# A change to a kernel

A Trainium2 kernel in raw Bass. Each change is traced through the code before it is run; then its result is given, and at the end why.

## The inputs

From the reference program:

~~~python
D_MODEL = 1024
BATCH = 1
SEQ = 256
DEPTH = 2
GRID_W = 64
Q_BLOCK = 128
EPS = 1e-6
MIN_FORGET = 1e-20
A_HEADS = 6
A_KV_HEADS = 2
A_GROUP = A_HEADS // A_KV_HEADS
A_HEAD_DIM = 64
A_AXIS_DIM = A_HEAD_DIM // 2
ROPE_THETA = 10000.0
A_WIDTH = A_HEADS * A_HEAD_DIM
A_KV_WIDTH = A_KV_HEADS * A_HEAD_DIM
B_HEADS = 4
B_HEAD_DIM = 48
B_V_DIM = 2 * B_HEAD_DIM
B_QK_WIDTH = B_HEADS * 2 * B_HEAD_DIM
B_WIDTH = B_HEADS * B_V_DIM
C_HEADS = 4
C_KEY_DIM = 64
C_VAL_DIM = 64
C_KEY_WIDTH = C_HEADS * C_KEY_DIM
C_VAL_WIDTH = C_HEADS * C_VAL_DIM
C_CHUNK = 16
D_MIX = A_WIDTH + B_WIDTH + C_VAL_WIDTH
IN_SPLITS = (A_WIDTH, A_KV_WIDTH, A_KV_WIDTH,
             B_QK_WIDTH, B_QK_WIDTH, B_WIDTH,
             C_KEY_WIDTH, C_KEY_WIDTH, C_KEY_WIDTH, C_VAL_WIDTH, C_VAL_WIDTH)
IN_COLS = A_WIDTH + 2 * A_KV_WIDTH + 2 * B_QK_WIDTH + B_WIDTH + 3 * C_KEY_WIDTH + 2 * C_VAL_WIDTH
D_FF = 2816
CONV_W = 3
HEAD_DIM = 64
D_MIX_2 = D_MODEL
D_FF_2 = 2752
NEG_INF = -1e30
def setup_inputs(seed=0):
    out = dict(first_inputs(seed))
    for name, value in second_inputs(seed + 1).items():
        if name != "x":
            out[name + "_2"] = value
    return out
def setup_inputs(seed=0):
    import zlib
    import numpy as np
    out = dict(_drawn_inputs(seed))
    spreads = {}
    factors = {'a_q_norm': 8.0,
     'a_k_norm': 8.0,
     'b_q_norm': 4.32,
     'b_k_norm': 4.499,
     'b_sub_norm': 4.035,
     'c_lb_logits': 3.246,
     'c_out_norm': 6.294,
     'conv_b': 3.641,
     'ev_conv_b_2': 4.69,
     'ev_ln_g_2': 3.803,
     'ev_ln_b_2': 22.419,
     'ev_q_norm_g_2': 8.0,
     'ev_k_norm_g_2': 8.0,
     'ev_sinks_2': 200.0,
     'od_q_norm_g_2': 8.0,
     'od_k_norm_g_2': 8.0,
     'od_pool_scale_2': 9.214}
    for name, (base, spread) in spreads.items():
        noise = np.random.default_rng([zlib.crc32(name.encode()), seed]).standard_normal(out[name].shape)
        drawn = base * np.exp(spread * noise) if base else spread * noise
        out[name] = __import__('jax').numpy.asarray(drawn.astype(out[name].dtype))
    for name, factor in factors.items():
        out[name] = (out[name] * factor).astype(out[name].dtype)
    return out
~~~

## The kernel

This version passes the check below. Parts that the changes do not touch are left out, as marked.

~~~python
import math
import numpy as np
P = 128
D = 1024
SEQ = 256
DC = D // P
FC = 22
KD = FC // 2
RING = 4
EPS = 1e-6
LOWEST = -3.0e38
PHASES = [("mix1", 0), ("ffn1", 0), ("mix1", 1), ("ffn1", 1), ("ffn2", 0), ("even", 0),
          ("ffn2", 1), ("ffn2", 2), ("odd", 0), ("ffn2", 3)]
IN_UNITS = {"mix1": 26, "even": 14, "odd": 16}
UNITS = {"mix1": 26 + 8, "even": 14 + 8, "odd": 16 + 8, "ffn1": 2 * FC + 16, "ffn2": 2 * FC - 1 + 16}
UP = {"ffn1": 2 * FC, "ffn2": 2 * FC - 1}
HALF = P // 2
M1_AQ, M1_AK, M1_AV, M1_CQ, M1_CF, M1_CB, M1_CG, M1_CV, M1_BV, M1_B = 0, 3, 4, 5, 7, 9, 11, 13, 15, 18
A_ORDER = [0, 3, 1, 4, 2, 5]
PRM = {}
def _prm_layout():
    at = 0
    for name, n in [("n1", 2 * 8), ("nf", 2 * 8), ("n2", 6 * 8), ("cw", 2 * 3 * FC), ("cb", 2 * FC), ("aq", 2), ("ak", 2),
                    ("bq", 2), ("bk", 2), ("lb", 4), ("ecw", 31 * 4), ("ecb", 4), ("lng", 4), ("lnb", 4),
                    ("eq", 1), ("ek", 1), ("oq", 1), ("ok", 1), ("ps", 4)]:
        PRM[name] = at
        at += n
    return at
NPRM = _prm_layout()
ROW_LAM, ROW_SUB, ROW_CON, ROW_SINK, NROW = 0, 384, 384 + 768, 384 + 768 + 512, 384 + 768 + 512 + 8
C_ID, C_PERM, C_ONE, C_BLK, C_COS, C_SIN, C_INV = 0, 128, 256, 384, 512, 768, 1024
NCONST = C_INV + 4 * 16
BIAS = {"mix1": 0, "even": 512, "odd": 1024}
NBIAS = {"mix1": 512, "even": 512, "odd": 1024}
LEVELS = [1, 2, 4, 8, 16, 32, 64]
# ... lines 36 to 43 left out
    row, col = t // 64, t % 64
    half = 16
# ... lines 46 to 66 left out
class Head:
    def __init__(self, rows, d, bias, v, vw, chunk, base, cnt=None, sink=None, h=0):
        self.rows, self.d, self.bias, self.v, self.vw = rows, d, bias, v, vw
        self.chunk, self.base, self.cnt, self.sink, self.h = chunk, base, cnt, sink, h
def build_program(nc, xin, wa, wb, prm_d, row_d, const_d, bias_d, mask_d, pw_d, out):
# ... lines 72 to 75 left out
    ACT, ALU, AX = mybir.ActivationFunctionType, mybir.AluOpType, mybir.AxisListType
    AP, ds = bass.AP, bass.ds
    NPH = len(PHASES)
    U0 = [sum(UNITS[k] for k, _ in PHASES[:n]) for n in range(NPH + 1)]
    NU = U0[-1]
# ... lines 81 to 85 left out
    def k_tiles(i):
        n = max(n for n in range(NPH) if U0[n] <= i)
        return KD if not is_mix[n] and i - U0[n] >= UP[PHASES[n][0]] else DC
    ctx = ExitStack()
    with ctx:
        def sb(name, shape, dt=f32, c=ctx):
            return c.enter_context(nc.sbuf_tensor(name, shape, dt))
        def sem(name):
            return ctx.enter_context(nc.semaphore(name))
# ... lines 95 to 108 left out
        sq = sb("sq", [P, 2 * SEQ])
# ... lines 110 to 113 left out
        gs = sb("gs", [P, 2, SEQ + 2])
# ... lines 115 to 131 left out
        at = sb("at", [P, 2, 4, SEQ])
        gb = [ctx.enter_context(nc.psum_tensor(f"gb{n}", [P, 512], f32)) for n in range(4)]
        mb = [ctx.enter_context(nc.psum_tensor(f"mb{n}", [P, 512], f32)) for n in range(4)]
# ... lines 135 to 144 left out
        ones = con[:, C_ONE:C_ONE + P]
        def yc(c, n=1):
            return y[:, c * SEQ:(c + n) * SEQ]
        def pair(ap):
            return ap.rearrange("p (a b) -> p a b", a=2)
        def mc(buf, c, n=1):
            return buf[:, c * SEQ:(c + n) * SEQ]
        def every_other(c):
            return view(y[:, c * SEQ:c * SEQ + 1], [[2 * SEQ, 4], [1, SEQ]])
        def col(name, n=0):
            return prm[:, PRM[name] + n:PRM[name] + n + 1]
        def view(ap, dims):
            return AP(ap.tensor, ap.offset, [list(ap.ap[0])] + dims)
        def level_bank(bank):
            return bank[:, :].rearrange("p (a b c) -> p a b c", a=2, b=2)
        def square_blocks(b):
            return view(at[:, 0, b, 0:1], [[2 * SEQ, 2], [4 * SEQ + P, 2], [1, P]])
        def cross_blocks(b):
            return view(at[:, 0, b, P:P + 1], [[2 * SEQ, 2], [4 * SEQ - P, 2], [1, P]])
        s_raw = [sem(f"raw_loaded{n}") for n in range(RING)]
        s_x0 = [sem(f"x_half_loaded{n}") for n in range(2)]
        s_prm, s_con, s_one, s_out = sem("params_loaded"), sem("consts_loaded"), sem("ones_loaded"), sem("out_written")
        s_sqx = sem("x_chunk_squared")
        s_hi, s_lo, s_pe = sem("w_hi_ready"), sem("w_lo_ready"), sem("unit_multiplied")
        s_y, s_xa, s_xo = sem("chunk_projected"), sem("x_high_half_added"), sem("x_updated")
        s_tap, s_c1, s_conv, s_gelu = sem("tap_ready"), sem("second_tap"), sem("conv_ready"), sem("gelu_ready")
        s_gu, s_guh, s_gul = sem("hidden_ready"), sem("hidden_hi_ready"), sem("hidden_lo_ready")
        s_acc, s_ss, s_lg = sem("squares_summed"), sem("x_sum_ready"), sem("x_log_ready")
# ... lines 173 to 177 left out
        s_eps, s_ini, s_inie = sem("eps_set"), sem("start_values"), sem("start_exps")
        NAMES = ("qk_squared qk_sums qk_log qk_rsd qk_normed v_transposed v_tokens scores maxima exps "
                 "probs probs_turned probsT attn_out mix_hi mix_lo").split()
        OWN = {"mix1": ("rotated roped attn_copied mix_psum mix_sbuf gate_sigs gates_ready k_packed level_scores diag_copied level_copied totals q_up k_up stats "
                        "stats_log stats_rsd c_copied").split(),
               "even": "sigmoids diagonals operands taps_multiplied convolved ln_operand ln_sum ln_log ln_rsd ln_out ln_sig".split(), "odd": ["mix_psum", "pooled"]}
        M = {n: {w: sem(f"{k}{l}_{w}") for w in NAMES + OWN[k]}
             for n, (k, l) in enumerate(PHASES) if k in IN_UNITS}
        def norm_gain(n):
            kind, l = PHASES[n]
            return {"mix1": ("n1", 8 * l), "ffn1": ("nf", 8 * l), "even": ("n2", 8), "odd": ("n2", 32),
                    "ffn2": ("n2", 8 * (0, 2, 3, 5)[l % 4])}[kind]
        def qk_groups(kind, l):
            if kind == "mix1":
                return ([(0, [("aq", l), ("aq", l)], 64), (2, [("aq", l), ("ak", l)], 64)] +
                        [(M1_B + 2 * h, [("bq", l), ("bk", l)], 48) for h in range(4)])
            if kind == "even":
                return [(9, [("ek", 0), ("eq", 0)], 64), (11, [("eq", 0), ("eq", 0)], 64), (13, [("eq", 0)], 64)]
            return [(4 + 2 * c, [("oq", 0), ("ok", 0)], 64) for c in range(4)]
        V_GROUPS = {"mix1": [(M1_AV, 1, 0), (M1_CG, 2, 768), (M1_CV, 2, 512), (M1_BV, 2, 128), (M1_BV + 2, 1, 384)],
                    "even": [(8, 1, 0)], "odd": [(0, 2, 0), (2, 2, 256)]}
        def heads(kind):
            if kind == "mix1":
                return ([Head([(M1_AQ + h % 3, M1_AK, 64 * (h // 3))], 64, None, 64 * (h // 3), 64, h % 3, 64 * (h // 3))
                         for h in A_ORDER] +
                        [Head([(M1_B + 2 * h, M1_B + 2 * h + 1, 0), (M1_B + 2 * h, M1_B + 2 * h + 1, 64)], 48,
                              -(2.0 ** (-2.0 * (h + 1))) * 48 ** 0.5, 128 + 96 * h, 96, None, 0, h=h) for h in range(4)])
            if kind == "even":
                return [Head([(10 + c, 9, 64 * g)], 64, 1.0, 64 * g, 64, 4 + c, 64 * g, sink=c + 4 * g)
                        for c in range(4) for g in range(2)]
            return [Head([(4 + 2 * (h // 2), 5 + 2 * (h // 2), 64 * (h % 2))], 64, 1.0, 64 * h, 64, h // 2, 64 * (h % 2), cnt=True)
                    for h in range(8)]
        OUT_CHUNKS = {"mix1": [0, 1, 2, 6, 7, 3, 4, 5], "even": [4, 5, 6, 0, 1, 2, 3, 7], "odd": [0, 4, 1, 5, 6, 2, 7, 3]}
        LATE = DC - 3
        SUM_AT = 2
        LATE_ROWS = DC - LATE
        ALL_DVE = 15
        B_BANKS = (gb[3], mb[3])
        SPLIT_BEHIND = {3: (LATE,), 7: (LATE + 1, LATE + 2)}
        ACT_SQUARES = (1, 3, 5, 6, 7)
        SQ0 = [DC + len(ACT_SQUARES) * sum(is_mix[:n - 1]) if n else 0 for n in range(NPH)]
        def row0(hs, t):
            return sum(len(h.rows) for h in hs[:t])
        NL = len(LEVELS)
        W = {"mix1": [(1, "sqr", 0), (3, "sum", 0), (3, "norm", 0), (3, "sqr", 1), (5, "sum", 1), (5, "norm", 1),
# ... lines 223 to 235 left out
                      (7, "conv", 9), (8, "taps", 3), (8, "conv", 10), (8, "diag", 4), (9, "turn", 0), (9, "convolved", 0),
                      (9, "conv", 11), (9, "diag", 5), (10, "diag", 6), (11, "sqr", 0), (11, "diag", 7), (12, "taps", 4),
                      (12, "sum", 0), (12, "norm", 0), (12, "sqr", 1), (13, "attn", 0), (13, "sum", 1), (13, "norm", 1),
                      (13, "sqr", 2), (13, "taps", 5), (14, "attn", 1), (14, "sum", 2), (14, "norm", 2), (14, "attn", 2),
                      (14, "taps", 6), (14, "attn", 3), (14, "taps", 7), (14, "attn", 4), (14, "convolved", 1),
                      (14, "attn", 5), (14, "ln", 0), (14, "ln", 1), (14, "attn", 6), (14, "ln", 2), (14, "attn", 7),
                      (14, "attn", 8), (14, "kout", 0), (14, "ln", 3), (14, "attn", 9), (14, "ln", 4),
                      (14, "kout", 1), (14, "attn", 10), (14, "ln", 5), (14, "ksplit", 0), (14, "attn", 11), (14, "ksplit", 1)],
             "odd": [(2, "turn", 0), (4, "turn", 1), (5, "sqr", 0), (6, "sum", 0), (6, "norm", 0), (7, "sqr", 1), (8, "sum", 1),
                     (8, "norm", 1), (8, "attn", 0), (9, "sqr", 2), (9, "attn", 1), (10, "sum", 2), (10, "norm", 2),
                     (10, "attn", 2), (11, "sqr", 3), (11, "attn", 3), (12, "sum", 3), (12, "norm", 3), (12, "attn", 4),
                     (13, "attn", 5), (14, "attn", 6), (14, "pool", 0), (15, "attn", 7), (15, "pool", 1), (16, "kout", 0),
                     (16, "attn", 8), (16, "pool", 2), (16, "attn", 9), (16, "kout", 1), (16, "pool", 3), (16, "ksplit", 0),
                     (16, "attn", 10), (16, "kout", 2), (16, "ksplit", 1), (16, "attn", 11), (16, "ksplit", 2)]}
        POST = [((384, 640, 64), [(mb[0], 6, 2)]), ((0, 384, 96), [(mb[1], 3, 2), (mb[3], 5, 1)])]
        def outputs(kind, what, t):
            if what == "attn":
                hs = heads(kind)
                return 1 if 4 <= t < len(hs) + 4 and hs[t - 4].chunk is not None and t % 2 == 1 else 0
            if what == "ln":
                return 4 if t == 4 else 0
            if what == "post":
                return len(POST[t][1])
            return {"pool": 1}.get(what, 0)
        def before(kind, what, t):
            n = 0
            for _, w, k in W[kind]:
                if (w, k) == (what, t):
                    return n
                n += outputs(kind, w, k)
        BIASED = {k: [hd.bias is not None for hd in heads(k) for _ in hd.rows] for k in W}
        MISC = mb[2]
        def sums_of(o):
            return gb[o % 4][:, o // 4 * SEQ:(o // 4 + 1) * SEQ]
        INIT_STEP = 8
        def bank_of(kind, u):
            if kind == "even":
                return u % 3
            return u % 4 if kind != "mix1" or u < 13 else u % 2
        def taps_of(part):
            return range(8 * part, min(31, 8 * part + 8))
        def freed_by(kind, u):
            return max([v + 1 for v in range(u) if bank_of(kind, v) == bank_of(kind, u)] + [0])
        def plan(kind, u):
            return [(what, t) for step, what, t in W[kind] if step == u]
        def row_owner(hs, r):
            return max(t for t in range(len(hs)) if row0(hs, t) <= r)
        def group_of(kind, l, c):
            return max(g for g, (c0, _, _) in enumerate(qk_groups(kind, l)) if c0 <= c)
        def placed(kind, what):
            return sum(w == what and g >= 0 for _, w, g in W[kind])
# ... lines 287 to 304 left out
            def load(i, slot, src, width):
                if not isinstance(i, int) or i >= RING:
                    sp.wait_ge(s_lo, i - (RING - 1))
                sp.dma_start(raw[:, slot, 0:width], src).then_inc(s_raw[slot], 16)
# ... lines 309 to 338 left out
        def _(pool):
            steps = [0]
            def link(ins):
                steps[0] += 1
                ins.then_inc(s_pch, 1)
                pool.wait_ge(s_pch, steps[0])
            nc.gpsimd.memset(gs[:, :, :], 0.0).then_inc(s_eps, 1)
            nc.gpsimd.memset(eps[:, :], EPS).then_inc(s_eps, 1)
            def norm(n):
                for c in range(DC):
                    pool.wait_ge(s_xo, DC * (n - 1) + c + 1)
                    xc = x[:, c * SEQ:(c + 1) * SEQ]
                    if c == 0:
                        link(nc.gpsimd.tensor_tensor(acc[:, :], xc, xc, ALU.mult))
                    else:
                        square = sq[:, 0:SEQ]
                        if is_mix[n - 1] and c in ACT_SQUARES:
                            pool.wait_ge(s_sqx, SQ0[n] + ACT_SQUARES.index(c) + 1)
                            square = mc(atf, c)
                        else:
                            link(nc.gpsimd.tensor_tensor(square, xc, xc, ALU.mult))
                        ins = nc.gpsimd.tensor_tensor(acc[:, :], acc[:, :], square, ALU.add)
                        if c < DC - 1:
                            link(ins)
                        else:
                            ins.then_inc(s_acc, 1)
            def square(m, n, g, group):
                c, gains, _ = group
                w = len(gains) * SEQ
                pool.wait_ge(s_y, Y0[n] + c + len(gains))
                if g >= 1:
                    pool.wait_ge(m["qk_normed"], g)
                nc.gpsimd.tensor_tensor(sq[:, 0:w], yc(c, len(gains)), yc(c, len(gains)), ALU.mult).then_inc(m["qk_squared"], 1)
            def key_level(m, b):
                w = LEVELS[b]
                src, dst, nblk = tt[b % 2], tt[(b + 1) % 2], SEQ // w
                step = src.shape[-1]
                pool.wait_ge(m["k_packed"], b + 1)
                if b == 0:
                    pool.wait_ge(m["gates_ready"], 1)
                    pool.wait_ge(m["level_scores"], 1)
                if b >= 1:
                    pool.wait_ge(m["totals"], b)
                for hp in range(2):
                    kv = view(kk[:, hp, 0, 0:1], [[2 * w, nblk // 2], [SEQ + w, 2], [1, w]])
                    tot = view(src[:, 3 * hp + 1, 1:2], [[2, nblk // 2], [step - 1, 2], [0, w]])
                    ins = nc.gpsimd.tensor_tensor(kv, kv, tot, ALU.mult)
                ins.then_inc(m["k_up"], 1)
                if b < NL - 1:
                    if b >= 1:
                        pool.wait_ge(m["q_up"], b)
                    pool.wait_ge(m["k_up"], b + 1)
                    nc.gpsimd.tensor_tensor(view(dst[:, 0, 0:1], [[dst.shape[-1], 6], [1, nblk // 2]]),
                                            view(src[:, 0, 0:1], [[step, 6], [2, nblk // 2]]),
                                            view(src[:, 0, 1:2], [[step, 6], [2, nblk // 2]]),
                                            ALU.mult).then_inc(m["totals"], 1)
            def pool_chunk(m, c, n):
                bufs = (qqf, kkf)
                pool.wait_ge(s_y, Y0[n] + 13 + c)
                if c == 0:
                    nc.gpsimd.memset(qqf[:, 0:8], 0.0)
                    nc.gpsimd.memset(kkf[:, 0:8], 0.0)
                link(nc.gpsimd.tensor_copy(qqf[:, 8:8 + SEQ], yc(12 + c)))
                for k in range(c + 1):
                    a, b = bufs[k % 2], bufs[(k + 1) % 2]
                    link(nc.gpsimd.tensor_tensor(b[:, 8:8 + SEQ], a[:, 8:8 + SEQ], a[:, 8 - 2 ** k:8 - 2 ** k + SEQ], ALU.add))
                p, sums = atf[:, c * SEQ:(c + 1) * SEQ], bufs[(c + 1) % 2]
                nc.gpsimd.tensor_tensor(p[:, 0:16], sums[:, 8:24], con[:, C_INV + 16 * c:C_INV + 16 * (c + 1)], ALU.mult)
                inv = con[:, C_INV + 16 * c + 15:C_INV + 16 * c + 16]
                link(nc.gpsimd.tensor_tensor(p[:, 16:SEQ], sums[:, 24:8 + SEQ], view(inv, [[0, SEQ - 16]]), ALU.mult))
                nc.gpsimd.tensor_tensor(p, p, yc(12 + c), ALU.subtract).then_inc(m["pooled"], 1)
            for n, (kind, l) in enumerate(PHASES):
                if n:
                    norm(n)
                if is_mix[n]:
                    for _, what, g in W[kind]:
                        if what == "sqr":
                            square(M[n], n, g, qk_groups(kind, l)[g])
                        elif what == "level" and g < NL:
                            key_level(M[n], g)
                        elif what == "pool":
                            pool_chunk(M[n], g, n)
                else:
                    F, G = F0[n], G0[n]
                    pool.wait_ge(s_rs, n + 1)
                    with pool.Fori(0, FC // 2) as it:
                        for j in range(2):
                            if kind == "ffn1":
                                pool.wait_ge(s_gelu, it * 2 + (G + j + 1))
                            else:
                                pool.wait_ge(s_tap, it * 2 + (F + j + 1))
                            nc.gpsimd.tensor_tensor(tap[:, j, :], tap[:, j, :], rstd[:, :], ALU.mult).then_inc(s_up, 1)
                            part = ds(it * (2 * SEQ) + j * SEQ, SEQ)
                            pool.wait_ge(s_guh, it * 2 + (F + j + 1))
                            nc.gpsimd.tensor_tensor(gul[:, part], gu[:, j, :], guh[:, part].bitcast(f32),
                                                    ALU.subtract).then_inc(s_gul, 1)
        @block.scalar
        def _(act):
            def split(i, slot, nt, loaded):
                act.wait_ge(s_raw[slot], loaded)
                if not isinstance(i, int) or i >= RING:
                    act.wait_ge(s_pe, i - (RING - 1))
                nc.scalar.activation(wh[:, slot, 0:nt * P], raw[:, slot, 0:nt * P], ACT.Copy).then_inc(s_hi, 1)
            def split_next(i):
                if i < NU:
                    split(i, i % RING, k_tiles(i), 16 * (i // RING + 1))
            def gain_hi(n, c):
                if n < NPH:
                    if n:
                        act.wait_ge(s_xo, c + (DC * (n - 1) + 1))
                    gain, g0 = norm_gain(n)
                    g = PRM[gain] + g0
                    if isinstance(c, int):
                        part, at0 = slice(c * SEQ, (c + 1) * SEQ), slice(g + c, g + c + 1)
                    else:
                        part, at0 = ds(c * SEQ, SEQ), ds(c + g, 1)
                    nc.scalar.activation(hh[:, part], x[:, part], ACT.Copy, scale=prm[:, at0]).then_inc(s_hh, 1)
            def square_x(n, c):
                if n < NPH and c in ACT_SQUARES:
                    nc.scalar.activation(mc(atf, c), x[:, c * SEQ:(c + 1) * SEQ], ACT.Square).then_inc(s_sqx, 1)
            def roots():
                nc.scalar.preload_act_table_set("natural_log_exp_and_others")
            def norm(n):
                if n == 0 or PHASES[n - 1][0] not in ("mix1", "odd"):
                    roots()
                act.wait_ge(s_ss, n + 1)
                nc.scalar.activation(rstd[:, :], MISC[:, 0:SEQ], ACT.Ln, bias=eps[:, 0:1], scale=1.0 / D).then_inc(s_lg, 1)
                act.wait_ge(s_lg, n + 1)
                nc.scalar.activation(rstd[:, :], rstd[:, :], ACT.Exp, scale=-0.5).then_inc(s_rs, 1)
            def softmax_exp(m, hs, t):
                h = hs[t]
                for k in range(len(h.rows)):
# ... lines 471 to 481 left out
                    if h.sink is not None:
                        for qt in range(2):
                            o = 2 * (r % 4) + qt
                            ins = nc.scalar.activation(small[:, 24 + o:25 + o], row[:, ROW_SINK + h.sink:ROW_SINK + h.sink + 1],
                                                       ACT.Exp, bias=small[:, o:o + 1])
                    ins.then_inc(m["exps"], 1)
            def pack_keys(m, v):
                w = LEVELS[v - 1]
# ... lines 490 to 495 left out
                for hp in range(2):
                    ins = nc.scalar.activation(kc[v % 2][:, hp, :].rearrange("p (a b c) -> p a b c", b=2, c=w),
                                               view(kk[:, hp, 0, 0:1], [[2 * w, SEQ // (2 * w)], [SEQ + w, 2], [1, w]]),
                                               ACT.Copy)
                ins.then_inc(m["k_packed"], 1)
            def attention(m, kind, hs, t):
                if 3 <= t < len(hs) + 3:
# ... lines 503 to 521 left out
            def do(what, g, m, n, kind, l):
                if what == "sum":
                    _, gains, d = qk_groups(kind, l)[g]
                    w = len(gains) * SEQ
                    act.wait_ge(m["qk_sums"], g + 1)
                    nc.scalar.activation(sq[:, 0:w], MISC[:, 0:w], ACT.Ln, bias=eps[:, 0:1], scale=1.0 / d).then_inc(m["qk_log"], 1)
                    act.wait_ge(m["qk_log"], g + 1)
                    nc.scalar.activation(sq[:, 0:w], sq[:, 0:w], ACT.Exp, scale=-0.5).then_inc(m["qk_rsd"], 1)
                elif what == "turn":
                    _, w, at0 = V_GROUPS[kind][g]
                    act.wait_ge(m["v_transposed"], g + 1)
                    nc.scalar.activation(tv[:, :, at0:at0 + w * P], pair(MISC[:, :])[:, :, 0:w * P], ACT.Copy).then_inc(m["v_tokens"], 1)
                elif what == "attn":
                    attention(m, kind, heads(kind), g)
                elif what == "gsig":
                    act.wait_ge(s_y, Y0[n] + M1_CG + 2)
                    nc.scalar.activation(atf[:, 0:8 * SEQ], yc(M1_CQ, 8), ACT.Sigmoid).then_inc(m["gate_sigs"], 1)
                    roots()
                elif what == "level":
# ... lines 541 to 616 left out
            def feed_forward(n, kind, l):
# ... lines 618 to 620 left out
                    def ahead(k):
                        if last:
                            split_next(i + k + RING)
                        else:
                            b = U + 2 * j + k + RING
                            split(it * 4 + b, b % RING, DC, it * 16 + 16 * (b // RING + 1))
# ... lines 627 to 667 left out
                def down(it, j, last):
                    b = U + UP[kind] + 2 * j + RING
                    for k in range(2):
                        if last:
                            split_next(it * 4 + b + k)
                            if k == 0:
                                gain_hi(n + 1, it * 2 + j)
                        else:
                            split(it * 4 + (b + k), (b + k) % RING, KD, it * 16 + 16 * ((b + k) // RING + 1))
                            if k == 0:
                                gain_hi(n + 1, it * 2 + j)
# ... lines 679 to 683 left out
                for j in range(2):
                    down(3, j, True)
            act.wait_ge(s_eps, 2)
            nc.scalar.activation(small[:, 0:1], eps[:, 0:1], ACT.Copy)
            split_next(0)
# ... lines 689 to 705 left out
        def _(dve):
            steps = [0]
            def link(ins):
                steps[0] += 1
                ins.then_inc(s_dch, 1)
                dve.wait_ge(s_dch, steps[0])
            def link_second(ins):
                steps[0] += 1
                ins.then_inc(s_dch, 1)
                dve.wait_ge(s_dch, steps[0] - 1)
            def split(i, slot, nt):
                dve.wait_ge(s_hi, i + 1)
                nc.vector.tensor_tensor(wl[:, slot, 0:nt * P], raw[:, slot, 0:nt * P], wh[:, slot, 0:nt * P].bitcast(f32),
                                        ALU.subtract).then_inc(s_lo, 1)
            def high(i):
                slot = i % RING
                dve.wait_ge(s_raw[slot], 16 * (i // RING + 1))
                dve.wait_ge(s_pe, i - (RING - 1))
                nc.vector.tensor_copy(wh[:, slot, 0:DC * P], raw[:, slot, 0:DC * P]).then_inc(s_hi, 1)
            def split_next(i):
                if i < NU:
                    split(i, i % RING, k_tiles(i))
            def gain_lo(n, c):
                if n < NPH:
                    dve.wait_ge(s_hh, c + (DC * n + 1))
                    gain, g0 = norm_gain(n)
                    g = PRM[gain] + g0
                    if isinstance(c, int):
                        part, at0 = slice(c * SEQ, (c + 1) * SEQ), slice(g + c, g + c + 1)
                    else:
                        part, at0 = ds(c * SEQ, SEQ), ds(c + g, 1)
                    nc.vector.scalar_tensor_tensor(out=hl[:, part], in0=x[:, part], scalar=prm[:, at0],
                                                   in1=hh[:, part].bitcast(f32), op0=ALU.mult, op1=ALU.subtract).then_inc(s_hl, 1)
            def start_values():
                dve.wait_ge(s_prm, 16)
# ... lines 741 to 763 left out
                        if h.bias is not None:
                            nc.vector.tensor_scalar(bqs[:, 4 * l + h.h:4 * l + h.h + 1], col("bq", l), 1.0 / h.bias, None, ALU.mult)
                    lam0 = 0.8 - 0.6 * math.exp(-0.3 * l)
                    link(nc.vector.tensor_tensor(par[:, 28 + l:29 + l], par[:, 13 + 2 * l:14 + 2 * l],
                                                 par[:, 12 + 2 * l:13 + 2 * l], ALU.subtract))
                    link(nc.vector.tensor_scalar(par[:, 28 + l:29 + l], par[:, 28 + l:29 + l], lam0, None, ALU.subtract))
            def norm(n):
                dve.wait_ge(s_rs, n + 1)
            def head_norm(m, g, kind, l):
                c, gains, _ = qk_groups(kind, l)[g]
                dve.wait_ge(m["qk_rsd"], g + 1)
                for k, (name, at0) in enumerate(gains):
                    gain = col(name, at0) if name != "bq" else bqs[:, 4 * l + (c - M1_B) // 2:4 * l + (c - M1_B) // 2 + 1]
                    ins = nc.vector.scalar_tensor_tensor(out=yc(c + k), in0=yc(c + k), scalar=gain,
                                                         in1=sq[:, k * SEQ:(k + 1) * SEQ], op0=ALU.mult, op1=ALU.mult)
                ins.then_inc(m["qk_normed"], 1)
            def rope(m, g):
                def both(at0):
                    return view(con[:, at0:at0 + 1], [[0, 2], [1, SEQ]])
                yv, tmp = pair(yc(2 * g, 2)), pair(ptb[:, 0, :])
                dve.wait_ge(m["rotated"], g + 1)
                nc.vector.tensor_tensor(tmp, pair(MISC[:, :]), both(C_SIN), ALU.mult)
                link(nc.vector.tensor_tensor(yv, yv, both(C_COS), ALU.mult))
                nc.vector.tensor_tensor(yv, yv, tmp, ALU.add).then_inc(m["roped"], 1)
            def gates(m, l, part):
                e, t0 = atf[:, 0:8 * SEQ], tt[0]
                if part == 1:
                    for hp in range(2):
                        nc.vector.tensor_scalar(kk[:, hp, :, :], t0[:, 3 * hp + 1:3 * hp + 3, :], -1.0, 1.0, ALU.mult, ALU.add)
                        last = nc.vector.tensor_tensor(qq[:, hp, :, :], t0[:, 3 * hp:3 * hp + 2, :],
                                                       view(yc(M1_CQ + hp)[:, 0:1], [[0, 2], [1, SEQ]]), ALU.mult)
                    last.then_inc(m["gates_ready"], 1)
                    return
                dve.wait_ge(m["gate_sigs"], 1)
                nc.vector.tensor_tensor(yc(M1_CQ, 2), yc(M1_CQ, 2), e[:, 0:2 * SEQ], ALU.mult)
                nc.vector.tensor_tensor(yc(M1_CG, 2), yc(M1_CG, 2), e[:, 6 * SEQ:8 * SEQ], ALU.mult)
                for hp in range(2):
                    lb, rest = par[:, 20 + 2 * l + hp:21 + 2 * l + hp], par[:, 24 + 2 * l + hp:25 + 2 * l + hp]
                    for slot, src in ((0, 4 + hp), (1, 2 + hp), (2, 4 + hp)):
                        last = nc.vector.tensor_scalar(t0[:, 3 * hp + slot, :], e[:, src * SEQ:(src + 1) * SEQ], rest, lb,
                                                       ALU.mult, ALU.add)
                link(last)
                link(nc.vector.tensor_scalar(t0[:, :, :], t0[:, :, :], 1e-20, None, ALU.max))
            def convolve(m, c, part):
                taps = PRM["ecw"] + 31 * c
                val, gate = yc(2 * c), yc(2 * c + 1)
# ... lines 810 to 821 left out
                if part == 3:
                    nc.vector.tensor_tensor(val, val, gate, ALU.add).then_inc(m["ln_operand"], 1)
            def operand_of(m, g):
                c = 2 * g + 1
                dve.wait_ge(m["sigmoids"], c + 1)
                nc.vector.memset(operand[g][:, 0:30], 0.0)
                nc.vector.tensor_tensor(operand[g][:, 30:30 + SEQ], yc(2 * c), yc(2 * c + 1), ALU.mult).then_inc(m["operands"], 1)
            def layer_norm(m, g):
                if g == 1:
# ... lines 831 to 842 left out
                elif g == 5:
                    done = before("even", "ln", 4)
                    for c in range(4):
                        dve.wait_ge(m["mix_hi"], done + c + 1)
                        nc.vector.tensor_tensor(mc(ml, c), yc(2 * c + 1), mc(mh, c).bitcast(f32), ALU.subtract).then_inc(m["mix_lo"], 1)
            def row_max(m, hs, t):
                h = hs[t]
# ... lines 850 to 900 left out
            def level(m, v):
# ... lines 902 to 911 left out
                for hp in range(2):
                    qv = view(qq[:, hp, 0, 0:1], [[2 * w, nblk // 2], [SEQ + w, 2], [1, w]])
                    tot = view(src[:, 3 * hp, 1:2], [[2, nblk // 2], [src.shape[-1] - 1, 2], [0, w]])
                    ins = nc.vector.tensor_tensor(qv, qv, tot, ALU.mult)
                ins.then_inc(m["q_up"], 1)
            def attention(m, kind, hs, t, l):
                if t < len(hs):
                    row_max(m, hs, t)
                if 1 <= t <= len(hs):
                    normalise(m, hs, t - 1, l)
                if outputs(kind, "attn", t):
                    j = (t - 4) // 2
                    c = hs[t - 4].chunk
                    dve.wait_ge(m["mix_hi"], before(kind, "attn", t) + 1)
                    nc.vector.tensor_tensor(mc(ml, c), mb[3][:, (j % 2) * SEQ:(j % 2 + 1) * SEQ],
                                            mc(mh, c).bitcast(f32), ALU.subtract).then_inc(m["mix_lo"], 1)
# ... lines 928 to 961 left out
            def out_lows(m, g):
                done = before("mix1", "post", g)
                for k, (bank, c, w) in enumerate(POST[g][1]):
                    dve.wait_ge(m["mix_hi"], done + k + 1)
                    nc.vector.tensor_tensor(mc(ml, c, w), bank[:, 0:w * SEQ], mc(mh, c, w).bitcast(f32),
                                            ALU.subtract).then_inc(m["mix_lo"], 1)
# ... lines 968 to 1025 left out
            def feed_forward(n, kind, l):
# ... lines 1027 to 1030 left out
                    def ahead(k):
                        if last:
                            split_next(i + k + RING)
                        else:
                            b = U + 2 * j + k + RING
                            split(it * 4 + b, b % RING, DC)
# ... lines 1037 to 1078 left out
                def down(it, j, last):
                    b = U + UP[kind] + 2 * j
                    def ahead(k):
                        if last:
                            split_next(it * 4 + b + k + RING)
                        else:
                            split(it * 4 + (b + k + RING), (b + k) % RING, KD)
# ... lines 1086 to 1088 left out
                    nc.vector.scalar_tensor_tensor(out=xc, in0=gb[j][:, 0:SEQ], scalar=1.0 if conv else 0.5, in1=xc,
                                                   op0=ALU.mult, op1=ALU.add).then_inc(s_xa, 1)
                    dve.wait_ge(s_xa, it * 2 + (X0[n] + j + 1))
                    nc.vector.scalar_tensor_tensor(out=xc, in0=gb[j][:, SEQ:2 * SEQ], scalar=1.0 if conv else 0.5, in1=xc,
                                                   op0=ALU.mult, op1=ALU.add).then_inc(s_xo, 1)
                    gain_lo(n + 1, it * 2 + j)
                    ahead(1)
# ... lines 1096 to 1116 left out
            for i in range(1, RING):
                split_next(i)
            dve.wait_ge(s_eps, 2)
            for n, (kind, l) in enumerate(PHASES):
                norm(n)
# ... lines 1122 to 1126 left out
        def _(pe):
            def tiles(i, slot, bank, nt, rhs_h, rhs_l, start, stop, ready=None):
                pe.wait_ge(s_lo, i + 1)
                for k in range(nt):
                    if ready is not None:
                        ready(k)
                    a, b = wh[:, slot, k * P:(k + 1) * P], wl[:, slot, k * P:(k + 1) * P]
                    nc.tensor.matmul(bank, a, rhs_h(k), start=start and k == 0, stop=False)
                    nc.tensor.matmul(bank, a, rhs_l(k), start=False, stop=False)
                    last = nc.tensor.matmul(bank, b, rhs_h(k), start=False, stop=stop and k == nt - 1)
                last.then_inc(s_pe, 1)
# ... lines 1138 to 1150 left out
            def norm(n):
                if n == 0:
                    pe.wait_ge(s_one, 16)
                    for c in range(DC):
                        pe.wait_ge(s_sqx, c + 1)
                        last = nc.tensor.matmul(MISC[:, 0:SEQ], ones, mc(atf, c), start=c == 0, stop=c == DC - 1)
                    last.then_inc(s_ss, 1)
                    return
                pe.wait_ge(s_acc, n)
                nc.tensor.matmul(MISC[:, 0:SEQ], ones, acc[:, :], start=True, stop=True).then_inc(s_ss, 1)
            def both_h(k):
                return view(mc(hh, k), [[DC * SEQ, 2], [1, SEQ]])
            def first_unit(n):
                i = U0[n]
                if n:
                    pe.wait_ge(s_xo, DC * n - 1)
                def ready(k):
                    pe.wait_ge(s_hl, DC * n + k + 1)
                if PHASES[n][0] == "ffn2":
                    joined(i, i % RING, gb[0], DC, both_h, lambda k: mc(hh, k), True, True, ready)
                else:
                    tiles(i, i % RING, gb[0][:, 0:SEQ], DC, lambda k: mc(hh, k), lambda k: mc(hl, k), True, True, ready)
                if n == 0 or not is_mix[n - 1]:
                    norm(n)
            def sum_within(n):
                return (lambda k: norm(n) if k == SUM_AT else None) if is_mix[n - 1] else None
            reader = [None]
            def take_misc(sem, value):
                if reader[0] is not None:
                    pe.wait_ge(*reader[0])
                reader[0] = (sem, value)
# ... lines 1182 to 1209 left out
                                                    view(qq[part, hp, 0, i * P:i * P + 1], dims), start=True, stop=True)
                        else:
                            last = nc.tensor.matmul(o, kk[part, hp, i, ts], qq[part, hp, 1 - i, (1 - i) * P:(2 - i) * P],
                                                    start=True, stop=True)
                last.then_inc(m["level_scores"], 1)
            def scores(m, kind, l, hs, t):
                need = max(group_of(kind, l, c) for qc, kc_, _ in hs[t].rows for c in (qc, kc_))
                pe.wait_ge(m["qk_normed"], need + 1)
                if kind == "mix1":
                    pe.wait_ge(m["roped"], 2)
                for k, (qc, kc_, b0) in enumerate(hs[t].rows):
                    r = row0(hs, t) + k
                    part = slice(b0, b0 + hs[t].d)
                    if r >= 2:
                        pe.wait_ge(m["maxima" if BIASED[kind][r - 2] else "exps"], r - 1)
                    for qt in range(2):
                        last = nc.tensor.matmul(mb[r % 2][:, qt * SEQ:(qt + 1) * SEQ],
                                                y[part, qc * SEQ + qt * P:qc * SEQ + (qt + 1) * P],
                                                y[part, kc_ * SEQ:(kc_ + 1) * SEQ], start=True, stop=True)
                    last.then_inc(m["scores"], 1)
            def turn_probs(m, hs, t):
                r = row0(hs, t) % 6
                pe.wait_ge(m["probs"], t + 1)
                take_misc(m["probsT"], t + 1)
                for kt in range(2):
                    for qt in range(2):
                        last = nc.tensor.transpose(mb[2][:, kt * SEQ + qt * P:kt * SEQ + (qt + 1) * P],
                                                   pr[:, r, qt * SEQ + kt * P:qt * SEQ + (kt + 1) * P], ident)
                last.then_inc(m["probs_turned"], 1)
            def attend(m, kind, hs, t):
                h = hs[t]
                groups = V_GROUPS[kind]
                pe.wait_ge(m["v_tokens"], 1 if kind == "mix1" and h.chunk is not None else len(groups))
                pe.wait_ge(m["probsT"], t + 1)
                pt = ptb[:, t % 2, :]
# ... lines 1245 to 1253 left out
                else:
                    j = t // 2
                    if j >= 1 and t % 2 == 0:
                        pe.wait_ge(m["mix_lo"], before(kind, "attn", 2 * j + 3) + 1)
                    for kt in range(2):
                        last = nc.tensor.matmul(mb[3][h.base:h.base + 64, (j % 2) * SEQ:(j % 2 + 1) * SEQ],
                                                tv[:, kt, h.v:h.v + h.vw], pt[:, kt * SEQ:(kt + 1) * SEQ], start=kt == 0, stop=kt == 1)
                last.then_inc(m["attn_out"], 1)
            def do(what, g, m, n, kind, l):
                if what == "sum":
                    w = len(qk_groups(kind, l)[g][1]) * SEQ
                    pe.wait_ge(m["qk_squared"], g + 1)
                    take_misc(m["qk_log"], g + 1)
                    nc.tensor.matmul(MISC[:, 0:w], con[:, C_BLK:C_BLK + P], sq[:, 0:w], start=True, stop=True).then_inc(m["qk_sums"], 1)
                elif what == "rotate":
                    pe.wait_ge(m["qk_normed"], g + 1)
                    take_misc(m["roped"], g + 1)
                    nc.tensor.matmul(MISC[:, :], con[:, C_PERM:C_PERM + P], yc(2 * g, 2), start=True, stop=True).then_inc(m["rotated"], 1)
                elif what == "turn":
                    c, w, _ = V_GROUPS[kind][g]
# ... lines 1274 to 1337 left out
                elif what == "pool":
                    pe.wait_ge(m["pooled"], g + 1)
                    take_misc(m["mix_lo"], before(kind, "pool", g) + 1)
                    nc.tensor.matmul(MISC[:, 0:SEQ], poolw[:, g, :], atf[:, g * SEQ:(g + 1) * SEQ], start=True,
                                     stop=True).then_inc(m["mix_psum"], 1)
            def operands_of(m, n, kind, r):
                pe.wait_ge(m["mix_lo"], (4, 4, 5, 5, 6)[r - 3] if kind == "mix1" and r >= 3 else r + 1)
            def out_block(n, kind, r, o):
                k = (o * LATE_ROWS + r - LATE) % DC if r >= LATE else o
# ... lines 1347 to 1359 left out
            def out_rows(m, n, kind, r):
                operands_of(m, n, kind, r)
                if r == 0:
                    pe.wait_ge(s_y, Y0[n] + IN_UNITS[kind])
                    if kind == "mix1":
                        pe.wait_ge(m["c_copied"], 1)
                        pe.wait_ge(m["attn_copied"], 3)
                for o in range(DC):
                    out_block(n, kind, r, o)
# ... lines 1369 to 1390 left out
            def feed_forward(n, kind, l):
                F, U = F0[n], U0[n]
# ... lines 1393 to 1413 left out
                def down(it, j, first):
                    for k in range(2):
                        b = U + UP[kind] + 2 * j + k
                        if not first and k == 0:
                            pe.wait_ge(s_xo, it * 2 + (DC * n + j - 1))
                        joined(it * 4 + b, b % RING, gb[j], KD,
                               lambda c: view(mc(guh, k * KD + c), [[FC * SEQ, 2], [1, SEQ]]),
                               lambda c: mc(guh, k * KD + c), k == 0, k == 1,
                               (lambda c: pe.wait_ge(s_gul, F + k * KD + c + 1)) if first and j == 0 else None)
# ... lines 1423 to 1433 left out
def units_of(w):
    k, n = w.shape
    return w.reshape(k // P, P, n // P, P).transpose(2, 1, 0, 3).reshape(n // P, P, k)
def up_units(gate, val):
    whole = gate.shape[1] // P * P
    g, v = units_of(gate[:, :whole]), units_of(val[:, :whole])
    units = np.stack([g, v], 1).reshape(2 * g.shape[0], P, -1)
    if whole < gate.shape[1]:
        units = np.concatenate([units, units_of(np.concatenate([gate[:, whole:], val[:, whole:]], 1))], 0)
    return units
def down_units(w):
    u = units_of(w)
    return u.reshape(DC, P, 2, KD * P).transpose(0, 2, 1, 3).reshape(2 * DC, P, KD * P)
def row_units(w, order):
    r = w.reshape(DC, P, DC, P)[order]
    late = r[DC - 3:].transpose(2, 0, 1, 3).reshape(3, DC, P, P).transpose(0, 2, 1, 3)
    return np.concatenate([r[:DC - 3], late], 0).reshape(DC, P, D)
def pad_to(a, n, axis):
    shape = list(a.shape)
    shape[axis] = n - shape[axis]
    return np.concatenate([a, np.zeros(shape, a.dtype)], axis)
def per_chunk(v):
    return v.reshape(-1, P).T
def kernel(**inputs):
# ... lines 1458 to 1462 left out
    def m1_columns(w):
        c = np.split(w, np.cumsum([384, 128, 128, 384, 384, 384, 256, 256, 256, 256]), axis=1)
        aq, ak, av, bq, bk, bv, cq, cf, cb, cv, cg = c
        aq = aq.reshape(D, 2, 3, 64).transpose(0, 2, 1, 3).reshape(D, 384)
        bq, bk = (pad_to(t.reshape(D, 8, 48), 64, 2).reshape(D, 512) for t in (bq, bk))
        bqk = np.stack([bq.reshape(D, 4, P), bk.reshape(D, 4, P)], 2).reshape(D, 1024)
        return np.concatenate([aq, ak, av, cq, cf, cb, cg, cv, bv, bqk], 1)
    def m1_rows(w):
        return np.concatenate([w[:384].reshape(2, 3, 64, D).transpose(1, 0, 2, 3).reshape(384, D), w[384:]], 0)
    def ev_columns(w):
        val, gate, q, k, v = np.split(w, np.cumsum([512, 512, 512, 128]), axis=1)
        q = q.reshape(D, 2, 4, 64).transpose(0, 2, 1, 3).reshape(D, 512)
        vg = np.stack([val.reshape(D, 4, P), gate.reshape(D, 4, P)], 2).reshape(D, 1024)
        return np.concatenate([vg, v, k, q], 1)
    def od_columns(w):
        q, k, v, u = np.split(w, 4, axis=1)
        qk = np.stack([q.reshape(D, 4, P), k.reshape(D, 4, P)], 2).reshape(D, 1024)
        return np.concatenate([v, qk, u], 1)
    def ev_rows(w):
        return np.concatenate([w[:512], w[512:].reshape(2, 4, 64, D).transpose(1, 0, 2, 3).reshape(512, D)], 0)
    wa, wb = [], []
    for kind, l in PHASES:
# ... lines 1485 to 1497 left out
    def both_heads(g):
        return np.concatenate([g, g])[:, None]
    def both_halves(g):
        return both_heads(pad_to(g, 64, 0))
# ... lines 1502 to 1512 left out
    ins = {
        "x": a["x"][0].T.reshape(DC, P, SEQ).transpose(1, 0, 2).reshape(P, DC * SEQ),
        "wa": np.concatenate(wa, 0), "wb": np.concatenate(wb, 0), "prm": prm, "row": row[None, :],
        "const": const, "bias": bias, "mask": mask, "pool_w": a["od_pool_w_2"][0].transpose(1, 0, 2),
    }
    ins = {f"in_{k}": np.ascontiguousarray(v) for k, v in ins.items()}
    nc = _bacc.Bacc("TRN2", target_bir_lowering=False, num_devices=1)
    args = [nc.dram_tensor(k, v.shape, _mybir.dt.from_np(v.dtype), kind="ExternalInput").ap() for k, v in ins.items()]
    args.append(nc.dram_tensor("out_x", (P, DC * SEQ), _mybir.dt.float32, kind="ExternalOutput").ap())
# ... lines 1522 to 1526 left out
~~~

## The check

Each version is built for the chip and then run in the instruction-level simulator with its race detector on. The run must end, and the outputs must be finite and agree with the reference within bounds. A version can fail by a data race, a semaphore race, a deadlock, NaN or inf, wrong values, a read of memory that it has not written, or a refusal by the build. The simulator fills memory that was never written with NaN and refuses most reads of bytes that still belong to an earlier tile.

## Change 1, to the kernel above

~~~diff
--- before.py
+++ after.py
@@ -155,6 +155,12 @@
             return prm[:, PRM[name] + n:PRM[name] + n + 1]
         def view(ap, dims):
             return AP(ap.tensor, ap.offset, [list(ap.ap[0])] + dims)
+        def half_key(kind, c, g):
+            if kind == "odd":
+                return yc(16 + 4 * g + (c - 5) // 2)
+            return gs[:, g, 1:SEQ + 1]
+        def rows_of(ap, g):
+            return ap[64 * g:64 * (g + 1)]
         def level_bank(bank):
             return bank[:, :].rearrange("p (a b c) -> p a b c", a=2, b=2)
         def square_blocks(b):
@@ -245,8 +251,8 @@
                      (8, "norm", 1), (8, "attn", 0), (9, "sqr", 2), (9, "attn", 1), (10, "sum", 2), (10, "norm", 2),
                      (10, "attn", 2), (11, "sqr", 3), (11, "attn", 3), (12, "sum", 3), (12, "norm", 3), (12, "attn", 4),
                      (13, "attn", 5), (14, "attn", 6), (14, "pool", 0), (15, "attn", 7), (15, "pool", 1), (16, "kout", 0),
-                     (16, "attn", 8), (16, "pool", 2), (16, "attn", 9), (16, "kout", 1), (16, "pool", 3), (16, "ksplit", 0),
-                     (16, "attn", 10), (16, "kout", 2), (16, "ksplit", 1), (16, "attn", 11), (16, "ksplit", 2)]}
+                     (16, "attn", 8), (16, "pool", 2), (16, "kout", 1), (16, "ksplit", 0), (16, "attn", 9), (16, "pool", 3),
+                     (16, "kout", 2), (16, "ksplit", 1), (16, "attn", 10), (16, "kout", 3), (16, "ksplit", 2), (16, "attn", 11)]}
         POST = [((384, 640, 64), [(mb[0], 6, 2)]), ((0, 384, 96), [(mb[1], 3, 2), (mb[3], 5, 1)])]
         def outputs(kind, what, t):
             if what == "attn":
@@ -369,6 +375,16 @@
                 if g >= 1:
                     pool.wait_ge(m["qk_normed"], g)
                 nc.gpsimd.tensor_tensor(sq[:, 0:w], yc(c, len(gains)), yc(c, len(gains)), ALU.mult).then_inc(m["qk_squared"], 1)
+            def empty_halves(n, kind):
+                if n:
+                    pool.wait_ge(s_acc, n)
+                else:
+                    pool.wait_ge(s_eps, 2)
+                for half in range(2):
+                    if kind == "odd":
+                        link(nc.gpsimd.memset(rows_of(yc(16 + 4 * half, 4), 1 - half), 0.0))
+                    else:
+                        link(nc.gpsimd.memset(rows_of(gs[:, half, 1:SEQ + 1], 1 - half), 0.0))
             def key_level(m, b):
                 w = LEVELS[b]
                 src, dst, nblk = tt[b % 2], tt[(b + 1) % 2], SEQ // w
@@ -411,6 +427,7 @@
                 if n:
                     norm(n)
                 if is_mix[n]:
+                    empty_halves(n, kind)
                     for _, what, g in W[kind]:
                         if what == "sqr":
                             square(M[n], n, g, qk_groups(kind, l)[g])
@@ -773,6 +790,13 @@
                 c, gains, _ = qk_groups(kind, l)[g]
                 dve.wait_ge(m["qk_rsd"], g + 1)
                 for k, (name, at0) in enumerate(gains):
+                    if name in ("ek", "ok"):
+                        for half in range(2):
+                            ins = nc.vector.scalar_tensor_tensor(out=rows_of(half_key(kind, c + k, half), half), in0=rows_of(yc(c + k), half),
+                                                                 scalar=rows_of(col(name, at0), half),
+                                                                 in1=rows_of(sq[:, k * SEQ:(k + 1) * SEQ], half),
+                                                                 op0=ALU.mult, op1=ALU.mult)
+                        continue
                     gain = col(name, at0) if name != "bq" else bqs[:, 4 * l + (c - M1_B) // 2:4 * l + (c - M1_B) // 2 + 1]
                     ins = nc.vector.scalar_tensor_tensor(out=yc(c + k), in0=yc(c + k), scalar=gain,
                                                          in1=sq[:, k * SEQ:(k + 1) * SEQ], op0=ALU.mult, op1=ALU.mult)
@@ -784,7 +808,14 @@
                 dve.wait_ge(m["rotated"], g + 1)
                 nc.vector.tensor_tensor(tmp, pair(MISC[:, :]), both(C_SIN), ALU.mult)
                 link(nc.vector.tensor_tensor(yv, yv, both(C_COS), ALU.mult))
-                nc.vector.tensor_tensor(yv, yv, tmp, ALU.add).then_inc(m["roped"], 1)
+                if g == 0:
+                    nc.vector.tensor_tensor(yv, yv, tmp, ALU.add).then_inc(m["roped"], 1)
+                    return
+                nc.vector.tensor_tensor(yc(2), yc(2), tmp[:, 0, :], ALU.add)
+                for half in range(2):
+                    ins = nc.vector.tensor_tensor(rows_of(half_key("mix1", 3, half), half), rows_of(yc(3), half),
+                                                  rows_of(tmp[:, 1, :], half), ALU.add)
+                ins.then_inc(m["roped"], 1)
             def gates(m, l, part):
                 e, t0 = atf[:, 0:8 * SEQ], tt[0]
                 if part == 1:
@@ -1219,13 +1250,16 @@
                     pe.wait_ge(m["roped"], 2)
                 for k, (qc, kc_, b0) in enumerate(hs[t].rows):
                     r = row0(hs, t) + k
-                    part = slice(b0, b0 + hs[t].d)
+                    if hs[t].chunk is None:
+                        part, key = slice(b0, b0 + hs[t].d), y[b0:b0 + hs[t].d, kc_ * SEQ:(kc_ + 1) * SEQ]
+                    else:
+                        part, key = slice(0, P), half_key(kind, kc_, b0 // 64)
                     if r >= 2:
                         pe.wait_ge(m["maxima" if BIASED[kind][r - 2] else "exps"], r - 1)
                     for qt in range(2):
                         last = nc.tensor.matmul(mb[r % 2][:, qt * SEQ:(qt + 1) * SEQ],
                                                 y[part, qc * SEQ + qt * P:qc * SEQ + (qt + 1) * P],
-                                                y[part, kc_ * SEQ:(kc_ + 1) * SEQ], start=True, stop=True)
+                                                key, start=True, stop=True)
                     last.then_inc(m["scores"], 1)
             def turn_probs(m, hs, t):
                 r = row0(hs, t) % 6
~~~

### Trace

1. Hunks in order.
   - `half_key` and `rows_of`: new views. Odd uses y chunks 16 to 23; mix1 and even use `gs[:, g, 1:SEQ+1]`.
   - `W["odd"]` tail: kout and ksplit move earlier, and `kout 3` is added.
   - `empty_halves` on GpSimd: zeroes the opposite 64 rows of each key copy.
   - The call after `norm(n)`, in mix phases.
   - `head_norm`: `ek`/`ok` keys go to `half_key` in two 64-row writes.
   - `rope` with g=1: chunk 2 in place, chunk 3 into gs.
   - `scores`: heads with a chunk contract over 128 rows.

2. Do the views stay in bounds and in the right place? For odd, `kc_ = 5 + 2*(h//2)` gives 5, 7, 9, 11, so `(c-5)//2` is 0 to 3. The chunks are 16..19 for g=0 and 20..23 for g=1. mix1 has 26 input units in y (B chunks run to 18+7=25), so chunk 23 exists. Odd itself uses v 0..3, qk 4..11 and u 12..15, so 16..23 hold nothing of this phase in the printed lines. For even the only key chunk is 9 and for mix1 it is 3, so ignoring `c` loses nothing. gs is [P, 2, 258], so columns 1..256 fit and the zero halo columns 0 and 257 are untouched.

3. Who writes each key byte before the PE reads 128 rows? With half=0, `rows_of(..., 1)` zeroes rows 64..127 of copy 0; with half=1, rows 0..63 of copy 1. `head_norm` writes rows 0..63 of copy 0 and 64..127 of copy 1. Together they cover all 128 rows and never overlap.

4. Is the zeroing ordered before the matmul? Each memset goes through `link`, which waits on `s_pch` for that memset's completion. GpSimd then reaches `square`, which raises `qk_squared`. The PE waits `qk_squared >= g+1` in "sum", and `scores` waits `qk_normed`, itself behind `qk_rsd`. For mix1 it also waits `roped >= 2`. The chain from memset to matmul is explicit.

5. Is the zeroing ordered after older users? At n=0, `pool.wait_ge(s_eps, 2)` covers both start memsets, gs's among them. At n=2, 5, 8, `norm(n)` waits `s_xo` for all eight chunks, and `s_acc` reaches n with that norm's last add: norm(1) gives 1, norm(2) gives 2. So `s_acc >= n` can be met and by GpSimd itself. The last `s_xo` follows the down products, which consume the hidden values made from gs. The lines of `feed_forward` that touch gs are left out, but a gs value that feeds a tap must be read before that tap's hidden chunk is multiplied. Old y readers lie phases earlier, behind the same `s_xo` waits, and it is these waits that order them.

6. Could the following ffn1 overwrite gs while scores still read it? The PE runs matmuls in program order, which the Trainium skill states as starting and completing in order, and ffn1's products follow the last scores. A writer of gs in ffn1 must first wait for such a product, so the reads are over.

7. `head_norm` counts. In even group 0 the gains are `[ek, eq]`: k=0 writes gs from chunk 9 and continues; k=1 writes chunk 10 and its instruction carries `qk_normed`. In odd the order is `[oq, ok]`, so the second half-write carries it. One increment per group in both. VectorE is strict FIFO per the skill, so the earlier writes in the group precede the last one. Operands of half 1 all begin at partition 64: output, y, sq and the gain column. Both SBUF tensor inputs start in the same quadrant, which avoids the documented hang.

8. `rope`. For g=1 the cosine multiply is linked before the adds. `tmp[:, 0, :]` and `yc(2)` are [128, 256]; the halves are [64, 256]. The product `tmp` is issued before the linked instruction on the same FIFO. `roped` gets one increment, on the last half. Chunk 3 now keeps an unfinished value; the A scores are its only later reader in the printed lines, and they read gs.

9. `scores` arithmetic. The stationary is y[0:128, 128 columns] and the moving operand [128, 256], giving a [128, 256] output, half of one bank. A head with g=0 sees chunk `qc` with the rows of both groups; rows 64..127 meet zeros, so they add 0 times a finite query. Are both query halves normalised in time? Group 0's `eq` or `oq` write covers all 128 rows in one instruction, and mix1's rope does likewise. B heads have `chunk` None and keep 48 rows of y. The column offset of 1 in gs is 4 bytes, aligned for fp32.

10. The moved schedule, output order. The old order gives attn5→0, pool0→4, attn7→1, pool1→5, pool2→6, attn9→2, pool3→7, attn11→3, equal to `OUT_CHUNKS["odd"]`. The new list keeps pool2, attn9, pool3, attn11 in that order, so `before` yields the same numbers. The `take_misc` sequence is also unchanged.

11. Can the earlier kouts stall? `operands_of` wants `mix_lo >= r+1`: kout 1 needs 2 (pool 0), kout 2 needs 3 (attn 7), kout 3 needs 4 (pool 1). All stand earlier in the list on every engine. kout accumulates into `gb`, while attention uses `mb`, so banks do not meet.

12. Weight slots. With RING 4, out row 3 is unit 16+3=19 of the phase, which is 15+4: the split made behind the last input unit. So kout 3 needs none of the ksplits. If ksplit g makes unit 20+g, it waits `s_pe` for kout g, which stands before it in the list: kout 0 before ksplit 0, 1 before 1, 2 before 2. No cycle appears.

13. Is the unequal count, four kouts and three ksplits, carried into the tail? `placed(kind, what)` counts by name, so it can give 4 and 3 separately. The tail lines that call it are left out, and nothing printed shows one count used for the other.

14. Forecast: no printed line gives a fault. The riskiest access is the PE's full 128-row read of the half-zeroed keys; the `link` on the memsets, placed before `qk_squared`, closes it. The remaining doubt is the hidden tail after the uneven kout and ksplit counts, and any unseen use of gs or y chunks 16..23 inside a mix phase. A pass is expected.

Verdict before the run: it passes the check (chance of passing: 86 in 100).

### Result

The version passed the check. It also gave the right result on a Trainium2 chip.

## Why change 1 passed

A near version failed with a data race:

~~~text
RaceCondition: Serialization hazard (Pool instruction with Q7 core 4 writing SBUF partitions 64-79 then Pool instruction with Q7 core 0 writing SBUF partitions 64-79): the earlier instruction is Pool instruction #6 and engine Pool is only synchronized with Pool instructions through #4 when the current instruction issues; two Q7 cores both reading, or both writing, the same 16 SBUF partitions at the same time can corrupt data and hang the Pool engine (seen on trn2 hardware). Make the Pool engine wait for the earlier instruction's completion before it issues the current one.
Earlier instruction:
[cut]
~~~

From that version to this one:

~~~diff
--- before.py
+++ after.py
@@ -252,6 +252,6 @@
                      (10, "attn", 2), (11, "sqr", 3), (11, "attn", 3), (12, "sum", 3), (12, "norm", 3), (12, "attn", 4),
                      (13, "attn", 5), (14, "attn", 6), (14, "pool", 0), (15, "attn", 7), (15, "pool", 1), (16, "kout", 0),
-                     (16, "attn", 8), (16, "pool", 2), (16, "attn", 9), (16, "kout", 1), (16, "pool", 3), (16, "ksplit", 0),
-                     (16, "attn", 10), (16, "kout", 2), (16, "ksplit", 1), (16, "attn", 11), (16, "ksplit", 2)]}
+                     (16, "attn", 8), (16, "pool", 2), (16, "kout", 1), (16, "ksplit", 0), (16, "attn", 9), (16, "pool", 3),
+                     (16, "kout", 2), (16, "ksplit", 1), (16, "attn", 10), (16, "kout", 3), (16, "ksplit", 2), (16, "attn", 11)]}
         POST = [((384, 640, 64), [(mb[0], 6, 2)]), ((0, 384, 96), [(mb[1], 3, 2), (mb[3], 5, 1)])]
         def outputs(kind, what, t):
@@ -376,10 +376,14 @@
                     pool.wait_ge(m["qk_normed"], g)
                 nc.gpsimd.tensor_tensor(sq[:, 0:w], yc(c, len(gains)), yc(c, len(gains)), ALU.mult).then_inc(m["qk_squared"], 1)
-            def empty_halves(kind):
+            def empty_halves(n, kind):
+                if n:
+                    pool.wait_ge(s_acc, n)
+                else:
+                    pool.wait_ge(s_eps, 2)
                 for half in range(2):
                     if kind == "odd":
-                        nc.gpsimd.memset(rows_of(yc(16 + 4 * half, 4), 1 - half), 0.0)
+                        link(nc.gpsimd.memset(rows_of(yc(16 + 4 * half, 4), 1 - half), 0.0))
                     else:
-                        nc.gpsimd.memset(rows_of(gs[:, half, 1:SEQ + 1], 1 - half), 0.0)
+                        link(nc.gpsimd.memset(rows_of(gs[:, half, 1:SEQ + 1], 1 - half), 0.0))
             def key_level(m, b):
                 w = LEVELS[b]
@@ -424,5 +428,5 @@
                     norm(n)
                 if is_mix[n]:
-                    empty_halves(kind)
+                    empty_halves(n, kind)
                     for _, what, g in W[kind]:
                         if what == "sqr":
~~~

The risk lies in GpSimd writes that start at partition 64. In `empty_halves`, half 0 clears `rows_of(gs[:, half, 1:SEQ + 1], 1 - half)`, rows 64 to 127. Cores are counted from an operand's start partition, so core 0 serves partitions 64-79 there, while core 4 serves them in full-height writes such as `nc.gpsimd.memset(eps[:, :], EPS)`. Different bytes do not help: the message's rule covers two cores both writing the same 16 partitions. The Trainium skill adds that consecutive Pool instructions are no barrier between the cores.

The near version had no wait before this memset. Its message reports core 4, then core 0, writing 64-79, with Pool #6 unfinished and synchronization only through #4. The pair is likely a start memset (`gs` or `eps`) and the first memset of phase 0; the message is cut before naming them.

Here `pool.wait_ge(s_eps, 2)` waits for both start memsets. In the later mix phases `pool.wait_ge(s_acc, n)` waits for the norm's last add, which is not linked. `link` on each new memset guards the other direction, before the next full-height instruction; the near run stopped before showing that. Before this change the printed GpSimd instructions all start at partition 0, so the core map never shifted.

The trace in hindsight. Step 3 names only `head_norm` as the writer: in mix1 `rope` writes the two halves, as steps 1 and 8 say. Steps 4 and 5 decided it by quoting `link`, `s_eps` and `s_acc`; recounting agrees: mix phases at n=2, 5, 8, and `s_acc` reaching n through that norm's last add. They were read as ordering of bytes, though: the shift of Q7 cores at start partition 64, which makes these waits necessary, was never raised. Steps 5, 12 and 13 leaned partly on left-out lines. The pass settles, for the simulator, the doubts about the tail and unseen uses of `gs` or y chunks 16 to 23, and the correct chip run agrees with it.

To carry over. When a change adds a GpSimd instruction that starts at a partition other than 0, check for a completion wait between it and its Pool neighbours on the same partitions, both before and after, even where the bytes differ.
